# A change to a kernel

A Trainium2 kernel in Tile. Each change is traced through the code before it is run; then its result is given, and at the end why.

## The inputs

From the reference program:

~~~python
D_MODEL = 1024
BATCH = 1
SEQ = 512
DEPTH = 1
DEC_BATCH = 8
DEC_SEQ = 4
PAST_LEN = 4096
PAGE_SIZE = 128
N_META = 16
N_HEADS = 8
QK_NOPE_DIM = 64
QK_ROPE_DIM = 32
V_HEAD_DIM = 64
Q_RANK = 256
KV_RANK = 256
CONV_CH = 512
CONV_WIDTH = 31
D_FF = 2816
ROPE_THETA = 10000.0
EPS = 1e-6
Q_BLOCK = 128
ATTN_WIDTH = N_HEADS * V_HEAD_DIM
MIX_WIDTH = ATTN_WIDTH + CONV_CH
Q_HEAD_DIM = QK_NOPE_DIM + QK_ROPE_DIM
IN_COLS = Q_RANK + KV_RANK + QK_ROPE_DIM + 2 * CONV_CH
SOFTMAX_SCALE = Q_HEAD_DIM ** -0.5
kernel_name = "hybrid_mla_conformer_conv_step"
_first_inputs = setup_inputs
_narrow_inputs = setup_inputs
~~~

The reference program's inputs, by name, type and shape:

~~~text
x_prompt: float32 [1, 512, 1024]
x_sample: float32 [8, 4, 1024]
cache_kv_latent: float32 [1, 320, 128, 256]
cache_k_rope: float32 [1, 320, 128, 32]
state_conv: float32 [1, 8, 30, 512]
page_table: int32 [8, 32]
meta_tokens: float32 [16, 1024]
ffn1_norm: float32 [1, 1024]
ffn1_w_gate: float32 [1, 1024, 2816]
ffn1_w_up: float32 [1, 1024, 2816]
ffn1_w_down: float32 [1, 2816, 1024]
mix_norm: float32 [1, 1024]
w_in: float32 [1, 1024, 1568]
q_norm: float32 [1, 256]
w_uq: float32 [1, 256, 768]
kv_norm: float32 [1, 256]
w_uk: float32 [1, 256, 8, 64]
w_uv: float32 [1, 256, 8, 64]
conv_w: float32 [1, 31, 512]
conv_b: float32 [1, 512]
conv_ln_g: float32 [1, 512]
conv_ln_b: float32 [1, 512]
attn_grp_norm: float32 [1, 512]
conv_grp_norm: float32 [1, 512]
w_out: float32 [1, 1024, 1024]
ffn2_norm: float32 [1, 1024]
ffn2_w_gate: float32 [1, 1024, 2816]
ffn2_w_up: float32 [1, 1024, 2816]
ffn2_w_down: float32 [1, 2816, 1024]
final_norm: float32 [1024]
~~~

## The kernel

This version passes the check below. Parts that the changes do not touch are left out, as marked.

~~~python
from contextlib import ExitStack
import concourse.bass as bass
import concourse.tile as tile
from concourse import mybir
from concourse._compat import with_exitstack
F32 = mybir.dt.float32
F32R = mybir.dt.float32r
I32 = mybir.dt.int32
AF = mybir.ActivationFunctionType
ALU = mybir.AluOpType
AX = mybir.AxisListType
D = 1024
KD = 8
FF = 2816
NF = 22
GROUPS = (8, 7, 7)
PLAIN1 = 5
PLAIN = 4
NP = 528
NS = 32
T = NP + NS
H2 = T // 2
HP2 = NP // 2
META = 16
NQ = T - META
HQ = NQ // 2
S0 = NQ - NS
H = 8
QT = 128
CW = 31
EPS = 1e-6
SCALE = 96.0 ** -0.5
NPOOL = 320
NEG = -1.0e30
PAD = CW - 1 - META
SEG = PAD + NP
GL = SEG + 8 * (CW - 1 + 4)
NORM0 = 15.5
NORM_LAT = 2.2
RS_LAT = 4.05
LAT_LAT = 1.5
SC_LAT = 4.41
PT_LAT = 0.82
US_LAT = 4.96
UP_LAT = 0.5
CS_LAT = 1.73
CN_LAT = 8.16
AN_LAT = 3.71
TAP_PACE = 1.05
CN_WAIT = 8.0
PAGE_TIME = 6.62
AHEAD = 3
NEW_AT = 12
WORKERS = 2
PAGE_LAT = 2.04
WEIGHT_TIME = 0.0
LAST_W = 30
STEPS = "q0k1plr23ue4567"
PLAN = [c for c in STEPS if c not in "pe"]
QS_LAT = 1.23
QN_LAT = 2.12
QL_LAT = 0.96
QB_LAT = 1.7
QSPLIT = 10
BANKS = dict(mm=4, sa=2, nr=1, cv=1)
BANK_OF = dict(mm="mm", nr="nr", sa="sa", pr="mm", cv="cv")
ENDS = [0, 0, 0, 1, 0, 0, 0, 0, 1, 1, 1, 1, 1, 1, 1, 1]
C_ID = 0
C_MASK = C_ID + 128
C_SMASK = C_MASK + 128
C_END = C_SMASK + 64
P_F1 = 0
P_MIX = 8
P_Q = 16
P_KV = 18
P_AG = 20
P_CG = 24
P_F2 = 28
P_FIN = 36
P_CB = 44
P_LG = 48
P_LB = 52
P_CWT = 56
P_END = P_CWT + 4 * CW
def v2(ap):
    return ap.rearrange("p (a b) -> p a b", a=2)
# ... lines 87 to 116 left out
):
    nc = tc.nc
    PS = bass.MemoryType.PSUM
    const = ctx.enter_context(tc.tile_pool(name="const", bufs=1))
    arena = ctx.enter_context(tc.tile_pool(name="arena", bufs=8))
    tmp = ctx.enter_context(tc.tile_pool(name="tmp", bufs=8))
    wpool = ctx.enter_context(tc.tile_pool(name="wpool", bufs=3))
    small = ctx.enter_context(tc.tile_pool(name="small", bufs=2))
    dram = ctx.enter_context(tc.tile_pool(name="dram", bufs=1, space=bass.MemoryType.DRAM))
    ps_s = ctx.enter_context(tc.tile_pool(name="ps_s", bufs=1, space=PS))
    slots = {"hq": 4, "x": 8, "y": 8, "z": 5, "w": 4, "g": 4}
    def U(tag, shape, dt=F32, name="u"):
        return arena.tile(shape, dt, tag=tag, bufs=slots[tag], name=name)
    def Tm(shape=None, name="t"):
        return tmp.tile(shape or [128, T], F32, tag="t", bufs=10, name=name)
    def MM(name="mm", who="mm"):
        return [SS([128, 512], name, who) for _ in range(2)]
    turn = [t for t in BANKS for _ in range(BANKS[t])]
    def MF():
        out = []
        for _ in range(2):
            turn.append(turn.pop(0))
            out.append(ps_s.tile([128, 512], F32, tag=turn[-1], bufs=BANKS[turn[-1]], name="mm"))
        return out
    def halves(fn, dst, ps, *srcs, r=slice(0, 128), n=HQ):
        for a in range(2):
            c = slice(a * n, a * n + n)
            last = fn(dst[:, c], ps[a][r, 0:n], *(x[:, c] for x in srcs))
        return last.ins
    def SS(shape, name="ss", who="mm"):
        return ps_s.tile(shape, F32, tag=BANK_OF[who], bufs=BANKS[BANK_OF[who]], name=name)
    def v_mul(o, i, x):
        return nc.vector.tensor_tensor(out=o, in0=i, in1=x, op=ALU.mult)
    def s_copy(o, i):
        return nc.scalar.activation(out=o, in_=i, func=AF.Copy)
    def S1(name, n=1, who=""):
        return small.tile([128, n], F32, tag=f"s{n}{who if n == 1 else ''}", bufs={1: {"": 2, "a": 12}.get(who, 8), NS: 2, 256: 4}[n], name=name)
    cst = const.tile([128, C_END], F32, name="cst")
    par = const.tile([128, P_END], F32, name="par")
    ones_c = const.tile([128, 128], F32, name="ones_c")
    unit = const.tile([128, 128], F32R, name="unit")
    lowm = const.tile([128, 1], F32, name="lowm")
    hlb = const.tile([128, 4], F32, name="hlb")
    epsb = const.tile([128, 1], F32, name="epsb")
    pg_sb = const.tile([8, 32], I32, name="pg_sb")
    pr_sb = const.tile([128, 64], I32, name="pr_sb")
    ln_sb = const.tile([128, 1], I32, name="ln_sb")
    ident = cst[:, C_ID:C_ID + 128]
    def col(c):
        return par[:, c:c + 1]
    def behind(ins, *others):
        for o in others:
            if o is not None:
                tc.add_manual_dep(ins.ins, o.ins.name, mybir.DependencyInfo(
                    mybir.DependencyClass.NoSync, mybir.DependencyReason.DATA), reason="the order in which the products need them")
        return ins
    stream = []
    first_new = set()
    prepared = set()
    def add_w(ap, n):
        stream.append((ap, n))
    def add_ffn(gu, dn, apart=0, plain=NF, skip=0):
        f0 = 0
        for nf in GROUPS:
            for f in range(f0, f0 + nf):
                if f == plain:
                    first_new.add(len(stream))
                if skip <= f < plain < NF:
                    prepared.add(len(stream))
                add_w(gu[f], 2048 if f < plain else 0)
            for d in range(KD - (apart if f0 + nf == NF else 0)):
                add_w(dn[d, :, 128 * f0:128 * (f0 + nf)], 128 * nf)
            f0 += nf
# ... lines 190 to 197 left out
    add_w(w_uv_t, 1024)
    for d, e in [(d, 1) for d in range(KD)] + [(d, 0) for d in range(KD)]:
        add_w(w_out_t[d, :, 512 * e:512 * e + 512], 512)
    mixers = range(mixers[0], len(stream))
# ... lines 202 to 214 left out
    def w_dma(upto):
        while st["dma"] < min(upto, len(subs)):
            i, c0, n = subs[st["dma"]]
            if n == 0:
# ... lines 219 to 224 left out
                st["dma"] += 1
                continue
            t = wpool.tile([128, n], F32, tag="wr", bufs=3, name="wr")
            nc.sync.dma_start(out=t, in_=stream[i][0][:, c0:c0 + n])
# ... lines 229 to 231 left out
    def w_split(upto):
        while st["split"] < min(upto, len(subs)):
# ... lines 234 to 236 left out
            if n == 0:
                splits[j] = seven(*subs[j][0:2])
                st["split"] += 1
                w_dma(j + 8)
                continue
            raw = raws.pop(j)
            hi = wpool.tile([128, n], F32R, tag="wh", bufs=3, name="wh")
            lo = wpool.tile([128, n], F32R, tag="wl", bufs=3, name="wl")
            nc.scalar.activation(out=hi, in_=raw, func=AF.Copy)
            eng = nc.vector if subs[j][0] in prepared else nc.gpsimd
            eng.tensor_tensor(out=lo, in0=raw, in1=hi.bitcast(F32), op=ALU.subtract)
            splits[j] = (hi, lo)
            st["split"] += 1
            w_dma(j + (3 if subs[j][0] in mixers else 4))
    def seven(i, m):
# ... lines 252 to 254 left out
        hi = wpool.tile([128, 512], F32R, tag="wh", bufs=3, name="wh")
        lo = wpool.tile([128, 512], F32R, tag="wl", bufs=3, name="wl")
        nc.scalar.activation(out=hi, in_=w, func=AF.Copy)
        ordered = i in first_new or (i - 1 in first_new and m == 0)
        ins = nc.vector.tensor_tensor(out=lo, in0=w, in1=hi.bitcast(F32), op=ALU.subtract)
        if ordered:
            last_sum[0] = behind(ins, last_sum[0])
        if m == 0:
            raws[i, "s"] = U("y" if i in first_new else "x", [128, 512], F32, "ws")
        if m < 4:
            t = raws[i, "s"]
            out, x, y, op = [(t, a21, a22, ALU.add), (t, t, a11, ALU.subtract), (t, a12, t, ALU.subtract),
                             (a11, a11, a21, ALU.subtract)][m]
            ins = nc.vector.tensor_tensor(out=out, in0=x, in1=y, op=op)
            last_sum[0] = behind(ins, last_sum[0]) if ordered else ins
        if m == 3:
            raws.pop((i, "s"))
# ... lines 272 to 275 left out
        def __init__(self):
            self.i = st["use"]
            self.j = first_sub[self.i]
            st["use"] += 1
        def at(self, c, n=128):
            j = self.j + c // 512
            c %= 512
            w_split(j + 1)
            hi, lo = splits[j]
            return hi[:, c:c + n], lo[:, c:c + n]
        def product(self, m):
            w_split(self.j + m + 1)
            return splits[self.j + m]
        def spent(self, m):
            splits.pop(self.j + m)
            w_split(self.j + m + 4)
        def done(self, c):
            j = self.j + c // 512
            splits.pop(j)
            w_split(j + 4)
    def mm3(ps, wh, wl, xh, xl, n, first, last, m=128):
        for o, pairs in ((0, ((wh, xh), (wh, xl))), (1, ((wl, xh),))):
            for j, (w, x) in enumerate(pairs):
                for a in range(2):
                    nc.tensor.matmul(
                        out=ps[a][:m, 0:n],
                        lhsT=w,
                        rhs=x[:, a * n:(a + 1) * n],
                        start=first and o == 0 and j == 0,
                        stop=last and o == 1,
                    )
    class Ev:
        def __init__(self):
            self.at = None
            self.val = None
        def set(self, val=None, after=0.0):
            self.at = clock[0] + after
            self.val = val
        @property
        def ready(self):
            return self.at is not None and self.at <= clock[0]
    class Sleep:
        def __init__(self, us):
            self.us = us
# ... lines 320 to 323 left out
    def spawn(gen, prio):
        serial[0] += 1
        procs.append([prio, serial[0], clock[0], None, gen])
    def run():
        while procs:
            ready = []
            nxt = None
            for p in procs:
                if p[3] is not None:
                    if p[3].at is None:
                        continue
                    t = max(p[3].at, p[2])
                else:
                    t = p[2]
                if t <= clock[0]:
                    ready.append(p)
                elif nxt is None or t < nxt:
                    nxt = t
            if not ready:
                assert nxt is not None, "processes wait for each other"
                clock[0] = nxt
                continue
            p = min(ready, key=lambda q: (q[0], q[1]))
            p[3] = None
            try:
                y = next(p[4])
            except StopIteration:
                procs.remove(p)
                continue
            if isinstance(y, Ev):
                p[3] = y
            elif isinstance(y, Sleep):
                p[2] = clock[0] + y.us
            else:
                clock[0] += y
                p[2] = clock[0]
# ... lines 360 to 362 left out
    def rsqrt(ssums, oi, q, t0=0, site=0, scale=1.0, times=1.0):
        p1 = SS([128, q], "p1", "nr")
        for i, ssum in enumerate(ssums):
            for j in range(4):
                nc.tensor.matmul(
                    out=p1[32 * j:32 * j + 32, :], lhsT=ones_c[:, 0:32], rhs=ssum[:, t0 + q * j:t0 + q * j + q],
                    start=(i == 0), stop=(i == len(ssums) - 1), tile_position=(0, 32 * j),
                )
        scale *= (0.5, 2.0, 1.0)[oi]
        r = tmp.tile([128, 3, q], F32, tag="r", bufs=1, name="r")
        r0, r1, rx = (r[:, i] for i in range(3))
        if times != 1.0:
            newton3(p1, r0, r1, rx, scale, times)
        else:
            newton(p1, r0, r1, scale)
        nc.vector.tensor_copy(out=r1.bitcast(F32R), in_=r0)
        rr = tmp.tile([128, q], F32R, tag="rr", bufs=1, name="rr")
        last_rsqrt[0] = nc.vector.scalar_tensor_tensor(out=rr, in0=r1, scalar=lowm[:, 0:1], in1=r0, op0=ALU.mult, op1=ALU.add)
        return rr
    def newton3(p1, r0, r1, rx, scale=1.0, times=1.0):
        x = rx
        i = r1.bitcast(I32)
        nc.vector.tensor_scalar(out=x, in0=p1, scalar1=scale, scalar2=EPS, op0=ALU.mult, op1=ALU.add)
        nc.vector.tensor_scalar(out=i, in0=x.bitcast(I32), scalar1=1, scalar2=None, op0=ALU.logical_shift_right)
        nc.vector.tensor_scalar(out=r0.bitcast(I32), in0=i, scalar1=-1.0, scalar2=1597463007.0, op0=ALU.mult, op1=ALU.add)
        for n in range(3):
            f = times if n == 2 else 1.0
            nc.vector.tensor_tensor(out=r1, in0=x, in1=r0, op=ALU.mult)
            nc.vector.scalar_tensor_tensor(out=r1, in0=r1, scalar=-0.5 * f, in1=r0, op0=ALU.mult, op1=ALU.mult)
            nc.vector.scalar_tensor_tensor(out=r0, in0=r1, scalar=1.5 * f, in1=r0, op0=ALU.add, op1=ALU.mult)
    def newton(p1, r0, r1, scale=1.0):
        nc.scalar.activation(out=r0, in_=p1, func=AF.Sqrt, scale=scale, bias=epsb[:, 0:1])
        nc.vector.reciprocal(out=r0, in_=r0)
        nc.vector.scalar_tensor_tensor(out=r1, in0=p1, scalar=EPS / scale, in1=r0, op0=ALU.add, op1=ALU.mult)
        nc.vector.scalar_tensor_tensor(out=r1, in0=r1, scalar=-0.5 * scale, in1=r0, op0=ALU.mult, op1=ALU.mult)
        nc.vector.scalar_tensor_tensor(out=r0, in0=r1, scalar=1.5, in1=r0, op0=ALU.add, op1=ALU.mult)
    def warm(n):
        ps = SS([128, 128], "warm")
        for _ in range(n):
            nc.tensor.matmul(out=ps, lhsT=ones_c, rhs=ones_c, start=True, stop=True)
    def spread(rb, r0, site=0):
        q = r0.shape[-1]
        for j in range(4):
            r = slice(32 * j, 32 * j + 2)
            p2 = SS([128, q], "p2", "nr" if site in (2, 3) else ("cv", "sa", "sa", "nr")[j] if site in (1, 6, 7) else ("cv", "nr")[j % 2])
            nc.tensor.matmul(out=p2, lhsT=unit[r], rhs=r0[r], start=True, stop=True, tile_position=(32 * j, 0))
            if j % 2 == 0:
                nc.scalar.activation(out=rb[:, q * j:q * j + q], in_=p2, func=AF.Copy)
            else:
                nc.vector.tensor_copy(out=rb[:, q * j:q * j + q], in_=p2)
    def rsqrt_proc(get_ssum, oi, ev, n=NQ, site=0, scale=1.0, times=1.0):
        q = n // 4
        r0 = rsqrt(get_ssum(), oi, q, 0, site, scale, times)
        yield 0.3
        yield Sleep(RS_LAT)
        rb = tmp.tile([128, n], F32, tag="rb", bufs=2, name="rb")
        spread(rb, r0, site)
        yield 0.95
        ev.set(rb)
    def rsqrt_after(us, get_ssum, oi, n, site):
        ev = Ev()
        def norm():
            yield Sleep(us)
            yield from rsqrt_proc(get_ssum, oi, ev, n, site)
        spawn(norm(), 0)
        return ev
    def square(part, after=None):
        sq = Tm([128, part.shape[-1]], "sq")
        behind(nc.scalar.activation(out=sq, in_=part, func=AF.Square), after)
        return sq
    def accumulate(s, part, after=None, lo=None):
        sq = square(part, after)
        if s is not None:
            behind(nc.vector.tensor_tensor(out=sq, in0=s, in1=sq, op=ALU.add), lo)
        return sq
    hs = [None] * 4
    def hk(k):
        return hs[k // 2][:, k % 2]
    class Split:
        def __init__(self, gain, n):
            self.g = gain
            self.n = n
            self.x = [None] * KD
            self.ssum = None
            self.ev = None
        def feed(self, k, square=True):
            xk = U("x", [128, 2, self.n], F32R, "xs")
            fed = nc.scalar.activation(out=xk[:, 0], in_=hk(k), func=AF.Copy, scale=col(self.g + k))
            self.lo = nc.vector.scalar_tensor_tensor(
                out=xk[:, 1], in0=hk(k), scalar=col(self.g + k), in1=xk[:, 0].bitcast(F32), op0=ALU.mult, op1=ALU.subtract
            )
            self.x[k] = xk
            if square:
                self.square(k)
            return fed
        def square(self, k, after=None):
            self.ssum = accumulate(self.ssum, hk(k), after, self.lo if after is not None else None)
            if k == KD - 1 and self.g != P_FIN:
                self.ev = rsqrt_after(NORM0 if self.g == P_F1 else NORM_LAT, lambda: [self.ssum], 0, self.n, {P_F1: 0, P_MIX: 1, P_F2: 7}[self.g])
    class Evict:
        def __init__(self, ev, most=2):
            self.ev = ev
            self.most = most
            self.q = []
        def add(self, fn):
            self.q.append(fn)
            self.flush()
        def flush(self):
            if self.ev.ready:
                for fn in self.q:
                    fn()
                self.q = []
        def room(self):
            self.flush()
            if len(self.q) >= self.most:
                yield self.ev
                self.flush()
        def drain(self):
            if self.q:
                yield self.ev
                self.flush()
    anchors = []
    def late(inst):
        tc.add_manual_dep(inst.ins, (anchors.pop(0) if len(anchors) > 1 else anchors[0]).name, mybir.DependencyInfo(
            mybir.DependencyClass.Sync, mybir.DependencyReason.DATA), reason="not before the mixers come near")
        return inst
    class Combos:
        def __init__(self, xs):
            self.xs = xs
            self.n = xs.n // 2
            self.tag = "w" if xs.n == T else "hq"
            self.at = {}
            self.sums = [{} for _ in range(4)]
        def split(self, k, names, src, tag, after=None):
            t = U(tag, [128, 2, src.shape[-1]], F32R, "xc")
            nc.scalar.activation(out=t[:, 0], in_=src, func=AF.Copy)
            behind(nc.vector.tensor_tensor(out=t[:, 1], in0=src, in1=t[:, 0].bitcast(F32), op=ALU.subtract), after)
            for i, name in enumerate(names):
                c = slice(i * self.n, i * self.n + self.n)
                self.at[name, k] = t[:, 0, c], t[:, 1, c]
        def steps(self):
            n = self.n
            for k in range(4):
                x, sums = {}, self.sums[k]
                def norm(i, k=k, x=x):
                    x[i] = Tm([128, 2 * n], "xn")
                    nc.vector.scalar_tensor_tensor(out=x[i], in0=hk(k + 4 * i), scalar=col(self.xs.g + k + 4 * i),
                                                   in1=self.xs.ev.val, op0=ALU.mult, op1=ALU.mult)
                def add(i, j, a, b, op=ALU.subtract, x=x, sums=sums):
                    if i not in sums:
                        sums[i] = Tm([128, 2, n], "xt")
                    nc.vector.tensor_tensor(out=sums[i][:, j], in0=a(), in1=b(), op=op)
                def b(i, j, x=x):
                    return lambda: x[i][:, j * n:j * n + n]
                def t(i, j, sums=sums):
                    return lambda: sums[i][:, j]
# ... lines 519 to 527 left out
        def last(self, k, tag="x"):
            self.split(k, ["t3", "t4"], self.sums[k].pop(1).rearrange("p a b -> p (a b)"), tag, last_sum[0])
    def seven_unit(w, cb, n, hid):
        def bank():
            turn.append(turn.pop(0))
            return ps_s.tile([128, n], F32, tag=turn[-1], bufs=BANKS[turn[-1]], name="mm")
        def mm(m, ps, name, first):
            wh, wl = w.product(m)
            for k in range(4):
                xh, xl = cb.at[name, k]
                c = slice(128 * k, 128 * k + 128)
                for j, (w_, x) in enumerate(((wh, xh), (wh, xl), (wl, xh))):
                    nc.tensor.matmul(out=ps, lhsT=w_[:, c], rhs=x, start=first and k == 0 and j == 0, stop=k == 3 and j == 2,
                                     skip_group_check=True)
                yield 0.376
            w.spent(m)
        def snap(src):
            s = Tm([128, n], "sn")
            nc.scalar.activation(out=s, in_=src, func=AF.Copy)
            return s
        def add(out, a, b):
            nc.vector.tensor_tensor(out=out, in0=a, in1=b, op=ALU.add)
        b1, b2, b3 = bank(), bank(), bank()
        g = Tm([128, 2 * n], "gu")
        yield from mm(0, b1, "b11", True)
        s1 = snap(b1)
        yield from mm(1, b2, "t1", True)
        s5 = snap(b2)
        yield from mm(2, b1, "t2", False)
# ... lines 557 to 562 left out
        s5 = None
        yield from mm(5, b3, "b21", True)
        add(g[:, 0:n], b3, s1)
        s1 = b3 = None
        last_silu[0] = nc.scalar.activation(out=g, in_=g, func=AF.Silu)
        yield from mm(6, b1, "t4", False)
        hv = Tm([128, 2 * n], "hv")
        for a, ps in ((0, b1), (1, b2)):
            c = slice(a * n, a * n + n)
            nc.vector.tensor_tensor(out=hv[:, c], in0=g[:, c], in1=ps, op=ALU.mult)
        x = U("y", [128, 2, 2 * n], F32R, "hid")
        nc.scalar.activation(out=x[:, 0], in_=hv, func=AF.Copy)
        behind(nc.vector.tensor_tensor(out=x[:, 1], in0=hv, in1=x[:, 0].bitcast(F32), op=ALU.subtract), last_sum[0])
        hid.append(x)
    def ffn(xs, hook, tail=None, plain=NF):
# ... lines 578 to 583 left out
        for gi, nf in enumerate(GROUPS):
            hid = []
            for f in range(nf):
                f_all += 1
                if f_all > plain:
                    yield from ev.drain()
                    xs.x = None
                    yield from seven_unit(Weights(), cb, n, hid)
                    continue
                gu = []
                w = Weights()
                pair = [MF()]
                for kh in range(2):
                    for j in range(2):
# ... lines 598 to 600 left out
                        for k in range(4 * kh, 4 * kh + 4):
                            mm3(pair[j], *w.at(1024 * kh + 512 * j + 128 * (k % 4)), xs.x[k][:, 0], xs.x[k][:, 1], n,
                                k == 0, k == KD - 1)
                            yield 0.715
                            ev.flush()
                            if plain < NF and xs.ev.ready:
                                if cb is None:
                                    cb = Combos(xs)
                                    steps = cb.steps()
                                if k % 3 < 2 and (step := next(steps, None)) is not None:
                                    step()
                                if f_all == plain and kh == 1 and j == 0 and k > 4:
                                    cb.last(k - 4, "x")
                        w.done(1024 * kh + 512 * j)
                    if f_all == plain:
                        for k in range(4 * kh, 4 * kh + 4):
                            xs.x[k] = None
                def evict(pair=pair, gu=gu, w=w):
                    for j in range(2):
                        t = Tm([128, 2 * n], "gu")
                        halves(v_mul, t, pair[j], xs.ev.val, n=n)
                        if j == 0:
                            last_silu[0] = nc.scalar.activation(out=t, in_=t, func=AF.Silu)
                        gu.append(t)
                    x = U("y", [128, 2, 2 * n], F32R, "hid")
                    hv = Tm([128, 2 * n], "hv")
                    nc.vector.tensor_tensor(out=hv, in0=gu[0], in1=gu[1], op=ALU.mult)
                    nc.scalar.activation(out=x[:, 0], in_=hv, func=AF.Copy)
                    eng = nc.vector if w.i in prepared else nc.gpsimd
                    eng.tensor_tensor(out=x[:, 1], in0=hv, in1=x[:, 0].bitcast(F32), op=ALU.subtract)
                    hid.append(x)
                ev.add(evict)
            yield from ev.drain()
            if gi == len(GROUPS) - 1:
                xs.x = cb = None
                table = nc.scalar.activation(out=S1("first"), in_=epsb, func=AF.Sqrt)
                tc.add_manual_dep(table.ins, last_silu[0].ins.name, mybir.DependencyInfo(
                    mybir.DependencyClass.NoSync, mybir.DependencyReason.DATA), reason="not before the last table is done with")
            for d in range(KD):
                if tail is not None and gi == len(GROUPS) - 1:
                    if d == 0:
                        ends = tail.load(128 * nf)
                    elif d == KD - 2:
                        yield from tail.run(ends, hid)
                        break
                ps = MF()
                w = Weights()
                for i in range(nf):
                    mm3(ps, *w.at(128 * i), hid[i][:, 0], hid[i][:, 1], n, i == 0, i == nf - 1)
                    if i % 4 == 3 or i == nf - 1:
                        w.done(128 * i)
                    yield 0.715
                last = halves(lambda o, i, x: nc.vector.scalar_tensor_tensor(
                    out=o, in0=i, scalar=0.5, in1=x, op0=ALU.mult, op1=ALU.add), hk(d), ps, hk(d), n=n)
                if gi > 0 and xs.n == T:
                    anchors.append(last)
                if gi == len(GROUPS) - 1:
                    hook(d)
    def proj(src, m=128, t0=0):
        w = Weights()
        ps = MM()
        for k in range(KD):
            mm3(ps, *w.at(m * k, m), src.x[k][:, 0, t0:T], src.x[k][:, 1, t0:T], (T - t0) // 2, k == 0, k == KD - 1, m)
            if (m * k + m) % 512 == 0:
                w.done(m * k)
            if k < KD - 1:
                yield 0.715
        return ps
    def latent_tile(src, ev, c, j, t0=0):
        yield from ev.room()
        ps = yield from proj(src, 128, t0)
        ev.add(lambda: halves(v_mul, c[:, j], ps, src.ev.val[:, t0:T], n=(T - t0) // 2))
        yield 0.715
    def latent_finish(c, gain, done):
        s = [square(c[:, j]) for j in range(2)]
        yield Sleep(LAT_LAT)
        ev = Ev()
        n = c.shape[-1]
        yield from rsqrt_proc(lambda: s, 1, ev, n, 2 if gain == P_Q else 3)
        s = None
        hi = U("z", [128, 2, n], F32R, "lh")
        lo = U("z", [128, 2, n], F32R, "ll")
        for j in range(2):
            nc.vector.scalar_tensor_tensor(
                out=c[:, j], in0=c[:, j], scalar=col(gain + j), in1=ev.val, op0=ALU.mult, op1=ALU.mult
            )
            nc.scalar.activation(out=hi[:, j], in_=c[:, j], func=AF.Copy)
            nc.vector.tensor_tensor(out=lo[:, j], in0=c[:, j], in1=hi[:, j].bitcast(F32), op=ALU.subtract)
        done.set((hi, lo), 4.0)
# ... lines 690 to 695 left out
    def acc(ct):
        return acc2[ct // 2][:, ct % 2]
    zs = []
    def conv_half(src, ev, j):
        yield from ev.room()
        ps = yield from proj(src)
        def evict():
            z = Tm(name="z")
            if j == 1:
                halves(v_mul, z, ps, src.ev.val, n=H2)
                nc.scalar.activation(out=z, in_=z, func=AF.Tanh, scale=0.5)
            else:
                halves(lambda o, i, x: nc.vector.scalar_tensor_tensor(out=o, in0=i, scalar=0.5, in1=x, op0=ALU.mult, op1=ALU.mult),
                       z, ps, src.ev.val, n=H2)
            zs.append(z)
        ev.add(evict)
        yield 0.715
    def conv_gate(ev, ct):
        yield from ev.drain()
        g = U("g", [128, GL], F32, "glu")
        seg = g[:, SEG:GL].rearrange("p (b s) -> p b s", b=8)
        nc.gpsimd.memset(g[:, 0:PAD], 0.0)
        late(nc.sync.dma_start(out=seg[:, :, 0:CW - 1], in_=state_t[:, ct]))
        nc.vector.scalar_tensor_tensor(
# ... lines 720 to 730 left out
    def scaled(a, gain, r, out=None):
        out = a if out is None else out
        nc.vector.scalar_tensor_tensor(out=out, in0=a, scalar=col(gain), in1=r, op0=ALU.mult, op1=ALU.mult)
        return out
    def split(a, eng, tag):
        o = U(tag, [128, 2, NQ], F32R, "mix")
        nc.scalar.activation(out=o[:, 0], in_=a, func=AF.Copy)
        eng.tensor_tensor(out=o[:, 1], in0=a, in1=o[:, 0].bitcast(F32), op=ALU.subtract)
        return o[:, 0], o[:, 1]
    def conv_proc():
        last_tap = None
        for ct in range(4):
# ... lines 743 to 750 left out
            for b in range(0, 8, 4):
                x = seg[:, b:b + 4, 0:4]
                x = bass.AP(tensor=x.tensor, offset=x.offset, ap=[*x.ap, [1, CW]])
                t = Tm([128, 4, 4, CW], "win")
                nc.gpsimd.tensor_tensor(out=t, in0=x, in1=taps.unsqueeze(1).unsqueeze(1).to_broadcast([128, 4, 4, CW]),
                                        op=ALU.mult)
                nc.vector.tensor_reduce(out=asm[:, b:b + 4], in_=t, op=ALU.add, axis=AX.X)
                t = None
            nc.vector.tensor_scalar(out=a[:, S0:NQ], in0=a[:, S0:NQ], scalar1=col(P_CB + ct), scalar2=None, op0=ALU.add)
            ps = SS([128, S0], "cacc", "cv")
            for tp in range(CW):
                w = col(P_CWT + ct * CW + tp)
                if tp == 0:
                    first_tap = nc.vector.tensor_scalar(out=ps, in0=g[:, 0:S0], scalar1=w, scalar2=col(P_CB + ct),
                                                        op0=ALU.mult, op1=ALU.add)
                    if last_tap is not None:
                        tc.add_manual_dep(first_tap.ins, last_tap.ins.name, mybir.DependencyInfo(
# ... lines 768 to 771 left out
                yield Sleep(TAP_PACE)
            nc.scalar.activation(out=a[:, 0:S0], in_=ps, func=AF.Copy)
            ps = None
            glu[ct] = None
            conv_sum(ct)
        spawn(conv_tail(), 0)
    def conv_sum(ct):
        if ct == 1:
            csum[0] = U("g", [128, NQ], F32, "cs")
            nc.gpsimd.tensor_tensor(out=csum[0], in0=acc(0), in1=acc(1), op=ALU.add)
        elif ct > 1:
            nc.gpsimd.tensor_tensor(out=csum[0], in0=csum[0], in1=acc(ct), op=ALU.add)
# ... lines 784 to 821 left out
    qlat = const.tile([128, 2, 2, 128], F32, name="qlat")
    qbd = const.tile([128, 2, 128], F32, name="qbd")
    kr = const.tile([64, T], F32, name="kr")
# ... lines 825 to 827 left out
    ccs = const.tile([128, 2, NS], F32, name="ccs")
    ot = [None, None]
    o_acc = [const.tile([128, 256], F32, name=f"o_acc{g}") for g in range(2)]
# ... lines 831 to 833 left out
    NCHUNK = 16
    last_page = [None]
    def load_chunk(i, after=None):
# ... lines 837 to 839 left out
        rope = small.tile([128, 2, 128], F32, tag="rope", bufs=AHEAD + 1, name="rope")
        tiles = [U("w" if i % 3 == 0 and i <= LAST_W else "y", [128, 2, 512], F32, "page") for _ in range(4)]
        for pg in range(2):
# ... lines 843 to 854 left out
            for b in range(4):
                last_page[0] = nc.sync.dma_start(out=tiles[b][:, pg], in_=pool_c[bass.ds(vals[b], 1)].rearrange("o p c -> p (o c)")).ins
                if after is not None and pg == 0:
                    tc.add_manual_dep(last_page[0], after.name, mybir.DependencyInfo(mybir.DependencyClass.Sync, mybir.DependencyReason.DATA), reason="slots")
# ... lines 859 to 880 left out
        rope, tiles, _ = chunks[i]
# ... lines 882 to 891 left out
    def chunk_pt(p):
        pt = SS([128, 2, 128], "pt", "sa")
        for pg in range(2):
            nc.tensor.transpose(out=pt[:, pg], in_=p[:, 128 * pg:128 * pg + 128], identity=ident)
        pts = S1("pts", 256)
        nc.scalar.activation(out=pts, in_=pt.rearrange("p a b -> p (a b)"), func=AF.Copy)
        return pts
    def chunk_pv(i, pts, al):
        g = i // NCHUNK
        _, tiles, _ = chunks.pop(i)
# ... lines 902 to 911 left out
    def add_o(g, ob, al):
        if al is None:
            nc.vector.tensor_copy(out=o_acc[g], in_=ob)
        else:
            nc.vector.scalar_tensor_tensor(out=o_acc[g], in0=o_acc[g], scalar=al[:, 0:1], in1=ob, op0=ALU.mult, op1=ALU.add)
# ... lines 917 to 936 left out
    def sample_end(g, done):
        rl = S1("rl", 1, "a")
        nc.vector.reciprocal(out=rl, in_=l_run[g])
        nc.vector.tensor_scalar(out=o_acc[g], in0=o_acc[g], scalar1=rl[:, 0:1], scalar2=None, op0=ALU.mult)
        yield Sleep(1.2)
        ps = SS([128, 2, 128], "ot", "sa")
        for kk in range(2):
            nc.tensor.transpose(out=ps[:, kk], in_=o_acc[g][:, 128 * kk:128 * kk + 128], identity=ident)
        ot[g] = Tm([128, 2, 128], "ot")
        nc.scalar.activation(out=ot[g], in_=ps, func=AF.Copy)
        yield 0.45
        done.set(None, 0.8)
# ... lines 949 to 1009 left out
    at = [None, None]
    kp, vt = [None] * 4, [None] * 3
    def keys(j):
        return (0, META) if j == 0 else (META + QT * (j - 1), QT)
    def v_of(j, hd):
        r = slice(32 * (hd % 2), 32 * (hd % 2) + META) if j == 0 else slice(0, QT)
        c = 64 * (hd // 2) if j == 0 else 64 * hd
        return vt[j // 2][r, j % 2, c:c + 64]
# ... lines 1018 to 1054 left out
    def unit_scores(i, qp, p, t):
        nk = META + QT * (t + 1)
        out = []
        rl = small.tile([QT, 2, 64], F32, tag=f"dgl{i}", bufs=1, name="rl")
# ... lines 1059 to 1111 left out
    def unit_pv(p, t, ptss, rl):
        if at[p // 2] is None:
            at[p // 2] = U("z", [128, 2, NQ], F32, "at")
        ps = SS([128, QT], "po", "pr")
        for j in range(t + 2):
            for o in range(2):
                nc.tensor.matmul(out=ps[64 * o:64 * o + 64], lhsT=v_of(j, 2 * p + o),
                                 rhs=ptss[0][32 * o:32 * o + META] if j == 0 else ptss[1][o][:, j - 1],
                                 start=(j == 0), stop=(j == t + 1), tile_position=(32 * o if j == 0 else 0, 64 * o))
        nc.vector.tensor_tensor(out=at[p // 2][:, p % 2, QT * t:QT * t + QT], in0=ps, in1=rl, op=ALU.mult)
# ... lines 1122 to 1135 left out
    hscr = dram.tile([128, KD, NQ], F32, name="hscr")
    def main():
# ... lines 1138 to 1178 left out
        def queries():
            qc = lat["q"] = U("z", [128, 2, NQ], F32, "qc")
            for j in range(2):
                yield from latent_tile(mix, ev, qc, j, META)
            yield from ev.drain()
            spawn(sample_latent(qc[:, :, S0:NQ]), 0)
            for i in range(1, AHEAD):
                load_chunk(i)
# ... lines 1187 to 1239 left out
        def latents(j):
            if j == 0:
                lat["c"] = U("z", [128, 2, T], F32, "cc")
            yield from latent_tile(mix, ev, lat["c"], j)
        def prompt_latent():
            yield from ev.drain()
            spawn(latent_finish(lat.pop("q")[:, :, 0:S0], P_Q, q_ev), 0)
        def rotary():
            yield from ev.room()
            ps = yield from proj(mix, 64)
            yield 0.715
            ta, tb, t0 = Tm(name="ta"), Tm(name="tb"), Tm(name="t0")
            halves(v_mul, t0[0:64], ps, mix.ev.val[0:64], r=slice(0, 64), n=H2)
            nc.vector.tensor_tensor(out=ta[32:64], in0=t0[0:32], in1=sinT[0:32], op=ALU.mult)
            nc.vector.tensor_tensor(out=tb[32:64], in0=t0[32:64], in1=cosT[32:64], op=ALU.mult)
            nc.vector.tensor_tensor(out=kr[32:64], in0=ta[32:64], in1=tb[32:64], op=ALU.add)
            nc.vector.tensor_copy(out=krs, in_=kr[32:64, NP:T])
            nc.sync.dma_start(out=kr_t, in_=kr[32:64])
        qp = []
        def prompt_queries():
            for _ in range(4):
                qp.append(U("hq", [128, 2, S0], F32, "qp"))
                nc.gpsimd.memset(qp[-1][0:32, 1], 0.0)
            if not q_ev.ready:
                yield q_ev
# ... lines 1265 to 1267 left out
            def uq(w, c0):
                ps = MM()
                for k in range(2):
                    mm3(ps, *w.at(512 * k + c0), qh[:, k], ql[:, k], n, k == 0, k == 1)
                return ps
# ... lines 1273 to 1281 left out
            for j in range(2):
                ps = uq(w, 128 * j)
                t1 = Tm([128, S0], "t1")
                halves(v_mul, t1, ps, cosT[:, META:NP], n=n)
                yield 1.35
                ps = uq(w, 256 + 128 * j)
                t2 = Tm([128, S0], "t2")
                halves(v_mul, t2, ps, sinT[:, META:NP], n=n)
                for i in range(4):
                    hd = 4 * j + i
                    r0 = slice(32 * i, 32 * i + 32)
                    dst = qp[hd // 2][64:96, 0] if hd % 2 == 0 else qp[hd // 2][32:64, 1]
                    nc.gpsimd.tensor_tensor(out=dst, in0=t1[r0], in1=t2[r0], op=ALU.add)
                yield 1.35
            w.done(0)
            w.done(512)
        def latents_end():
            yield from ev.drain()
            spawn(latent_finish(lat["c"], P_KV, c_ev), 0)
            spawn(latents_out(), 0)
        def latents_out():
# ... lines 1303 to 1305 left out
            for j in range(2):
                nc.sync.dma_start(out=kv_t[:, j], in_=cc[:, j])
            ps = SS([32, 256], "cn")
            for kk in range(2):
                nc.tensor.transpose(out=ps[:, 128 * kk:128 * kk + 128], in_=cc[:, kk, NP:T], identity=ident)
            nc.vector.tensor_copy(out=cn, in_=ps)
            nc.vector.tensor_copy(out=ccs, in_=cc[:, :, NP:T])
# ... lines 1313 to 1335 left out
        def attn_norm():
            for e in p_done + [s_done]:
                yield e
            s = [square(at[j // 2][:, j % 2]) for j in range(4)]
            yield Sleep(AN_LAT)
            ev = Ev()
            yield from rsqrt_proc(lambda: s, 2, ev, site=6)
            s = None
            for j in range(4):
                mix_a.append(split(scaled(at[j // 2][:, j % 2], P_AG + j, ev.val), nc.vector, "y"))
            at[0] = at[1] = None
            a_ev.set(None, 2.0)
        spawn(attn_norm(), 0)
        def out_half(parts):
            ps = MM()
            w = Weights()
            for i in range(4):
                mm3(ps, *w.at(128 * i), *parts[i], HQ, i == 0, i == 3)
                if i == 3:
                    w.done(0)
                yield 0.715
            halves(lambda o, i, x: nc.vector.tensor_tensor(out=o, in0=i, in1=x, op=ALU.add), hk(d), ps, hk(d))
        yield conv_done
        yield w_free
        for j in range(4):
            hs[j] = U("w", [128, 2, NQ], F32, "h")
            nc.sync.dma_start(out=hs[j], in_=hscr[:, 2 * j:2 * j + 2, :])
        for d in range(KD):
            yield from out_half(conv_out)
        yield a_ev
        f2 = Split(P_F2, NQ)
        for d in range(KD):
            yield from out_half(mix_a)
            f2.feed(d)
        for i in range(4):
            conv_out[i] = None
        mix_a.clear()
        qp.clear()
        cosT = sinT = None
        fin = Split(P_FIN, NQ)
        class Tail:
            def load(self, n):
                raw = [U("x", [128, n], F32, "er") for _ in range(2)]
                out = []
                for i in range(2):
                    nc.sync.dma_start(out=raw[i], in_=f2_d[KD - 2 + i, :, 128 * NF - n:])
                for i in range(2):
                    hi, lo = U("x", [128, n], F32R, "eh"), U("x", [128, n], F32R, "el")
                    nc.scalar.activation(out=hi, in_=raw[i], func=AF.Copy)
                    nc.gpsimd.tensor_tensor(out=lo, in0=raw[i], in1=hi.bitcast(F32), op=ALU.subtract)
                    out.append((hi, lo))
                return out
            def run(self, ends, hid):
                hg = Tm([128, 2, HQ], "hg"), U("x", [128, 3, HQ], F32, "hg")
                for a in range(2):
                    for k in range(2):
                        nc.scalar.activation(out=hg[a][:, k], in_=hk(k)[:, a * HQ:a * HQ + HQ], func=AF.Copy, scale=col(P_FIN + k))
                ps = [[SS([128, HQ], "mm") for _ in range(2)] for _ in range(2)]
                steps = [self.norm(a, ps[a], hg[a]) for a in range(2)]
                nf = len(hid)
                for a in range(2):
                    for i in range(2):
                        wh, wl = ends[i]
                        for f in range(nf):
                            w = slice(128 * f, 128 * f + 128)
                            for j, (w_, x) in enumerate(((wh, 0), (wh, 1), (wl, 0))):
                                nc.tensor.matmul(out=ps[a][i], lhsT=w_[:, w], rhs=hid[f][:, x, a * HQ:(a + 1) * HQ],
                                                 start=(f == 0 and j == 0), stop=(f == nf - 1 and j == 2))
                            if a == 1 and (i, f) in ((0, 4), (1, 3)):
                                next(steps[0])
                            yield 0.36
                        h = hk(KD - 2 + i)[:, a * HQ:a * HQ + HQ]
                        nc.vector.scalar_tensor_tensor(out=h, in0=ps[a][i], scalar=0.5, in1=h, op0=ALU.mult, op1=ALU.add)
                        sq = Tm([128, HQ], "sq")
                        nc.scalar.activation(out=sq, in_=h, func=AF.Square)
                        self.sq = getattr(self, "sq", []) + [sq]
                        if a == 1 and i == 0:
                            nc.scalar.activation(out=hg[1][:, 2], in_=h, func=AF.Copy, scale=col(P_FIN + KD - 2))
                for a in ENDS:
                    next(steps[a], None)
            def norm(self, a, ps, hg):
                c = slice(a * HQ, a * HQ + HQ)
                r0 = rsqrt([fin.ssum[:, c]] + self.sq[2 * a:2 * a + 2], 0, HQ // 4)
                yield
                rb = Tm([128, HQ], "rb")
                spread(rb, r0)
                y = Tm([128, 2, HQ], "y")
                nc.gpsimd.tensor_tensor(out=y, in0=hg[:, 0:2], in1=rb.unsqueeze(1).to_broadcast([128, 2, HQ]), op=ALU.mult)
                nc.scalar.dma_start(out=y_t[:, 0:2, c], in_=y)
                yield
                for k in range(2, KD):
                    if k % 2 == 0:
                        y = Tm([128, 2, HQ], "y")
                    if k == 6 and a == 1:
                        nc.gpsimd.tensor_tensor(out=y[:, 0], in0=hg[:, 2], in1=rb, op=ALU.mult)
                        yield
                        continue
                    ins = nc.vector.scalar_tensor_tensor(out=y[:, k % 2], in0=hk(k)[:, c], scalar=col(P_FIN + k), in1=rb,
                                                         op0=ALU.mult, op1=ALU.mult)
                    if a == 0 and k >= 4:
                        tc.add_manual_dep(ins.ins, last_rsqrt[0].ins.name, mybir.DependencyInfo(
                            mybir.DependencyClass.NoSync, mybir.DependencyReason.DATA), reason="the last norm comes first")
                    if k % 2 == 1:
                        nc.sync.dma_start(out=y_t[:, k - 1:k + 1, c], in_=y)
                    yield
        yield from ffn(f2, fin.square, Tail(), PLAIN)
    nc.vector.memset(ones_c, 1.0 / 512)
    warm(14)
    nc.vector.memset(epsb, EPS)
    first = S1("first")
    nc.scalar.activation(out=first, in_=epsb, func=AF.Sqrt)
    nc.sync.dma_start(out=par, in_=params)
    nc.vector.tensor_scalar(out=unit, in0=ones_c, scalar1=512.0, scalar2=None, op0=ALU.mult)
    nc.vector.memset(lowm, -1.0)
    for j in range(4):
        nc.vector.memset(lowm[32 * j:32 * j + 1], 0.0)
    nc.vector.tensor_scalar(out=hlb, in0=par[:, P_LB:P_LB + 4], scalar1=0.5, scalar2=None, op0=ALU.mult)
    spawn(main(), 5)
    run()
_OUT_SHAPES = [(128, KD, NQ), (128, 2, T), (32, T), (128, 4, CW - 1), (128, 4, 8, CW - 1)]
def _constants():
    import numpy as np
    c = np.zeros((128, C_END), np.float32)
    c[:, C_ID:C_ID + 128] = np.eye(128, dtype=np.float32)
    half = 16
    inv = np.float32(10000.0) ** (-np.arange(half, dtype=np.float32) / np.float32(half))
    pos = np.concatenate([np.arange(NP), np.tile(4096 + np.arange(4), 8)]).astype(np.float32)
    ang = (pos[None, :] * inv[:, None]).astype(np.float32)
    cos, sin = np.cos(ang), np.sin(ang)
    rot = np.stack([np.tile(np.concatenate([cos, cos]), (4, 1)), np.tile(np.concatenate([-sin, sin]), (4, 1))], axis=1)
    i = np.arange(128)
    c[:, C_MASK:C_MASK + 128] = np.where(i[None, :] <= i[:, None], 0.0, NEG)
    row_b, row_s = i // 32, i % 4
    t = np.arange(NS)
    for g in range(2):
        ok = (t[None, :] // 4 == (4 * g + row_b)[:, None]) & (t[None, :] % 4 <= row_s[:, None])
        c[:, C_SMASK + NS * g:C_SMASK + NS * g + NS] = np.where(ok, 0.0, NEG)
    return c, rot
def _layout(inputs):
    import numpy as np
    a = {k: np.asarray(v) for k, v in inputs.items()}
    def rows(w, n):
        return w.reshape(n, 128, -1).transpose(1, 0, 2)
    def vec(v):
        return v.reshape(-1, 128).T
    consts, rot = _constants()
    x = np.concatenate([a["meta_tokens"], a["x_prompt"][0], a["x_sample"].reshape(NS, D)])
    out = {"x_t": x.T.reshape(KD, 128, T).transpose(1, 0, 2), "consts": consts, "rope_t": rot}
    par = [vec(a["ffn1_norm"][0]), vec(a["mix_norm"][0]), vec(a["q_norm"][0]), vec(a["kv_norm"][0]),
           vec(a["attn_grp_norm"][0]), vec(a["conv_grp_norm"][0]), vec(a["ffn2_norm"][0]), vec(a["final_norm"]),
# ... lines 1486 to 1488 left out
    for n in ("1", "2"):
        gu = np.stack([a[f"ffn{n}_w_gate"][0], a[f"ffn{n}_w_up"][0]])
        gu = gu.reshape(2, KD, 128, NF, 128).transpose(3, 0, 2, 1, 4)
        gu = gu.reshape(NF, 2, 128, 2, 512).transpose(0, 2, 3, 1, 4)
        out[f"f{n}_gu"] = gu.reshape(NF, 128, 2048)
        dn = a[f"ffn{n}_w_down"][0].reshape(NF, 128, KD, 128).transpose(2, 1, 0, 3)
        out[f"f{n}_d"] = dn.reshape(KD, 128, NF * 128)
    w_in = a["w_in"][0]
    swap = np.r_[16:32, 0:16]
    order = [w_in[:, 0:128], w_in[:, 128:256], w_in[:, 256:384], w_in[:, 384:512]]
    for ct in range(4):
        order += [w_in[:, 544 + 128 * ct:672 + 128 * ct], w_in[:, 1056 + 128 * ct:1184 + 128 * ct]]
    out["w_in_t"] = np.stack([rows(w, KD).reshape(128, KD * 128) for w in order])
    wr = w_in[:, 512:544]
    out["w_r_t"] = rows(np.concatenate([wr[:, swap], wr], axis=1), KD).reshape(128, KD * 64)
    uq = a["w_uq"][0].reshape(256, H, 96)
    nope = uq[:, :, 0:64].reshape(256, 512)
# ... lines 1506 to 1511 left out
    out["w_uv_t"] = rows(a["w_uv"][0].reshape(256, 512), 2).reshape(128, 1024)
    out["w_out_t"] = a["w_out"][0].reshape(KD, 128, KD, 128).transpose(2, 1, 0, 3).reshape(KD, 128, KD * 128)
    c = a["cache_kv_latent"][0]
    ct = c.transpose(0, 2, 1).reshape(NPOOL, 2, 128, 128).transpose(0, 2, 1, 3).reshape(NPOOL, 128, 256)
# ... lines 1516 to 1524 left out
_INS = ["x_t", "consts", "rope_t", "params", "f1_gu", "f1_d", "f2_gu", "f2_d", "w_in_t", "w_r_t", "w_uq_t", "w_uk_t", "w_ukT",
        "w_uv_t", "w_out_t", "pool_c", "pool_r", "state_t", "pages", "pages_rep", "lane"]
def kernel(**inputs):
# ... lines 1528 to 1533 left out
    for name in _INS:
        arrays[f"in_{name}"] = laid[name]
        args.append(nc.dram_tensor(f"in_{name}", laid[name].shape, mybir.dt.from_np(laid[name].dtype), kind="ExternalInput").ap())
    for i, shape in enumerate(_OUT_SHAPES):
        args.append(nc.dram_tensor(f"out_{i}", shape, F32, kind="ExternalOutput").ap())
    with tile.TileContext(nc, schedule_with_timeline_sim=True) as tc:
        kernel_body(tc, *args)
    r = run_bass_kernel_spmd(nc, [arrays], core_ids=[0])
# ... lines 1542 to 1552 left out
~~~

## The check

Each version is built for the chip and then run in the instruction-level simulator with its race detector on. The run must end, and the outputs must be finite and agree with the reference within bounds. A version can fail by a data race, a semaphore race, a deadlock, NaN or inf, wrong values, a read of memory that it has not written, or a refusal by the build. The simulator fills memory that was never written with NaN and refuses most reads of bytes that still belong to an earlier tile. Tile gives a tile its slot at its first write; tiles of one tag take their slots in the order in which the code first writes them, while other ready work may be reordered; a deadlock over slots is found when the kernel is built.

## Change 1, to the kernel above

~~~diff
--- before.py
+++ after.py
@@ -156,6 +156,7 @@
     ones_c = const.tile([128, 128], F32, name="ones_c")
     unit = const.tile([128, 128], F32R, name="unit")
     lowm = const.tile([128, 1], F32, name="lowm")
+    quad = const.tile([128, 4], F32, name="quad")
     hlb = const.tile([128, 4], F32, name="hlb")
     epsb = const.tile([128, 1], F32, name="epsb")
     pg_sb = const.tile([8, 32], I32, name="pg_sb")
@@ -410,6 +411,14 @@
                 nc.scalar.activation(out=rb[:, q * j:q * j + q], in_=p2, func=AF.Copy)
             else:
                 nc.vector.tensor_copy(out=rb[:, q * j:q * j + q], in_=p2)
+    def spread_once(r0):
+        q = r0.shape[-1]
+        rd = tmp.tile([128, 4, q], F32R, tag="t", bufs=10, name="rd")
+        nc.vector.tensor_tensor(out=rd, in0=r0.bitcast(F32).unsqueeze(1).to_broadcast([128, 4, q]),
+                                in1=quad.unsqueeze(2).to_broadcast([128, 4, q]), op=ALU.mult)
+        p2 = SS([128, 4 * q], "p2", "nr")
+        nc.tensor.matmul(out=p2, lhsT=unit, rhs=rd.rearrange("p j q -> p (j q)"), start=True, stop=True)
+        return p2
     def rsqrt_proc(get_ssum, oi, ev, n=NQ, site=0, scale=1.0, times=1.0):
         q = n // 4
         r0 = rsqrt(get_ssum(), oi, q, 0, site, scale, times)
@@ -638,7 +647,7 @@
                     mybir.DependencyClass.NoSync, mybir.DependencyReason.DATA), reason="not before the last table is done with")
             for d in range(KD):
                 if tail is not None and gi == len(GROUPS) - 1:
-                    if d == 0:
+                    if d == 2:
                         ends = tail.load(128 * nf)
                     elif d == KD - 2:
                         yield from tail.run(ends, hid)
@@ -1386,7 +1395,7 @@
                     out.append((hi, lo))
                 return out
             def run(self, ends, hid):
-                hg = Tm([128, 2, HQ], "hg"), U("x", [128, 3, HQ], F32, "hg")
+                hg = [Tm([128, 2, HQ], "hg") for _ in range(2)]
                 for a in range(2):
                     for k in range(2):
                         nc.scalar.activation(out=hg[a][:, k], in_=hk(k)[:, a * HQ:a * HQ + HQ], func=AF.Copy, scale=col(P_FIN + k))
@@ -1409,16 +1418,15 @@
                         sq = Tm([128, HQ], "sq")
                         nc.scalar.activation(out=sq, in_=h, func=AF.Square)
                         self.sq = getattr(self, "sq", []) + [sq]
-                        if a == 1 and i == 0:
-                            nc.scalar.activation(out=hg[1][:, 2], in_=h, func=AF.Copy, scale=col(P_FIN + KD - 2))
                 for a in ENDS:
                     next(steps[a], None)
             def norm(self, a, ps, hg):
                 c = slice(a * HQ, a * HQ + HQ)
                 r0 = rsqrt([fin.ssum[:, c]] + self.sq[2 * a:2 * a + 2], 0, HQ // 4)
                 yield
+                p2 = spread_once(r0)
                 rb = Tm([128, HQ], "rb")
-                spread(rb, r0)
+                nc.scalar.activation(out=rb, in_=p2, func=AF.Copy)
                 y = Tm([128, 2, HQ], "y")
                 nc.gpsimd.tensor_tensor(out=y, in0=hg[:, 0:2], in1=rb.unsqueeze(1).to_broadcast([128, 2, HQ]), op=ALU.mult)
                 nc.scalar.dma_start(out=y_t[:, 0:2, c], in_=y)
@@ -1426,11 +1434,7 @@
                 for k in range(2, KD):
                     if k % 2 == 0:
                         y = Tm([128, 2, HQ], "y")
-                    if k == 6 and a == 1:
-                        nc.gpsimd.tensor_tensor(out=y[:, 0], in0=hg[:, 2], in1=rb, op=ALU.mult)
-                        yield
-                        continue
-                    ins = nc.vector.scalar_tensor_tensor(out=y[:, k % 2], in0=hk(k)[:, c], scalar=col(P_FIN + k), in1=rb,
+                    ins = nc.vector.scalar_tensor_tensor(out=y[:, k % 2], in0=hk(k)[:, c], scalar=col(P_FIN + k), in1=p2,
                                                          op0=ALU.mult, op1=ALU.mult)
                     if a == 0 and k >= 4:
                         tc.add_manual_dep(ins.ins, last_rsqrt[0].ins.name, mybir.DependencyInfo(
@@ -1447,8 +1451,10 @@
     nc.sync.dma_start(out=par, in_=params)
     nc.vector.tensor_scalar(out=unit, in0=ones_c, scalar1=512.0, scalar2=None, op0=ALU.mult)
     nc.vector.memset(lowm, -1.0)
+    nc.vector.memset(quad, 0.0)
     for j in range(4):
         nc.vector.memset(lowm[32 * j:32 * j + 1], 0.0)
+        nc.vector.memset(quad[32 * j:32 * j + 2, j:j + 1], 1.0)
     nc.vector.tensor_scalar(out=hlb, in0=par[:, P_LB:P_LB + 4], scalar1=0.5, scalar2=None, op0=ALU.mult)
     spawn(main(), 5)
     run()
~~~

### Trace

1. The diff in order.
 - `quad`: a new const tile [128, 4] F32, 16 bytes per partition.
 - `spread_once`: a new tile `rd` [128, 4, q] F32R in tag "t" (10 slots), a `tensor_tensor` on VectorE, a new PSUM tile `p2` [128, 4q] in tag "nr", and one matmul.
 - `tail.load` moves from d == 0 to d == 2. Its six tiles use tag "x" (8 slots).
 - `hg`: both tiles are now `Tm([128, 2, HQ])` in tag "t". The "x" tile and its third plane are gone.
 - `run`: the copy into `hg[1][:, 2]` is removed.
 - `norm`: `spread(rb, r0)` becomes `p2 = spread_once(r0)` plus a ScalarE copy to `rb`. The GpSimd case k == 6, a == 1 is removed. The vector products read `in1=p2` instead of `rb`.
 - Set-up: memsets of `quad`.

2. Who writes `quad` before its first read? `nc.vector.memset(quad, 0.0)` covers all 128 rows. The loop then writes rows 32j and 32j+1 of column j, starting at partitions 0, 32, 64 and 96. Both are traced before `run()`, so every byte is written under that name.

3. Are the values of `spread_once` right? With HQ = 272, q = 68 and `rd` is [128, 4, 68]. `rr` is r1·lowm + r0. Row 32j has lowm 0 and gives the rounded r0; row 32j+1 has lowm -1 and gives the remainder. All 128 rows of `rr` are written, because the four matmuls of `rsqrt` fill rows 32j to 32j+31 of `p1`. `quad` keeps rows 32j and 32j+1 in block j and zeroes the others. `unit` is 512 · 1/512 = 1, so column 68j+c of `p2` is the sum of the two rows of quadrant j, on every partition. That is what `spread` built in four pieces, so the values hold.

4. Operand legality. The moving operand is 272 wide and the output is 1088 bytes, under one 2 KiB bank. `rd` is written as F32R by VectorE. The `scalar_tensor_tensor` takes `hk(k)` from SBUF and `p2` from PSUM; the Trainium skill's PSUM page allows VectorE at most one PSUM tensor input, and there is exactly one. GpSimd still reads `rb`, not `p2`, so it stays off PSUM. Legal as printed.

5. Space. `rd` has 272 floats and each `hg` 544, against the 560 of `Tm()`, so tag "t" does not grow. `quad` adds 32 bytes, its 16 padded to 32. Slots of tag "t" near the spread of a = 0: two `hg`, `fin.ssum`, three `sq`, `rd`, `rb` and `y` make 9 of 10. This closes.

6. Does the moved `tail.load` come before its use? `ends` is bound at d == 2 and used at d == KD - 2 = 6. The trips d = 2 to 5 go on to `Weights()` as before. Two `raw` and four `hi`/`lo` tiles make 6 of 8 "x" slots, after `xs.x = cb = None`. `Tail.load` takes nothing from the weight stream. Closed. The removed `hg[1][:, 2]` had one reader, which is removed too; k == 6 now reads `hk(6)`, written by the product just before its `sq`.

7. How long does `p2` live, and what else needs its bank? `BANKS = dict(mm=4, sa=2, nr=1, cv=1)`, so "nr" has one slot. In `rsqrt`, `p1 = SS([128, q], "p1", "nr")` takes that same slot. Before the change, a spread tile ended with its copy to `rb`. Now `p2` is read by the products for k = 2 to 7.

8. The generator calls by hand. For a = 0, the first `next(steps[0])` at (i, f) = (0, 4) runs `rsqrt`: `p1` takes "nr" and ends when Newton is through. The second, at (1, 3), runs `spread_once`: `p2` takes "nr" after that `p1`; then `rb`, `y` and the first store. After the loops, `ENDS = [0, 0, 0, 1, 0, 0, 0, 0, 1, ...]`:
 - ENDS[0]: a = 0, k = 2, reads `p2`.
 - ENDS[1]: k = 3, reads `p2`.
 - ENDS[2]: k = 4, reads `p2`; its manual edge names the `last_rsqrt[0]` of a = 0, already past.
 - ENDS[3] = 1: `steps[1]` runs `rsqrt` for a = 1. Its `p1` is a new tile of tag "nr", and its matmuls write it.
 - ENDS[4], [5], [6]: a = 0, k = 5, 6, 7, each reading the `p2` of a = 0.
 - ENDS[7]: the generator of a = 0 ends.

9. Can the `p1` of a = 1 get the slot? Its first matmul needs "nr" free. The tile there is the `p2` of a = 0, which is released only when all its accessors are done, and those include the products k = 5, 6 and 7, written later. Could those products simply be moved ahead of `rsqrt`? For a = 0 and k >= 4 the code adds a manual edge to `last_rsqrt[0].ins.name`. At ENDS[4] to [6], `last_rsqrt[0]` has been set again by ENDS[3], in `last_rsqrt[0] = nc.vector.scalar_tensor_tensor(out=rr, ...)` of a = 1. So these products must come after the last instruction of that `rsqrt`.

10. The loop closes. The matmul of `p1` (a = 1) waits for `p2` (a = 0) to be released; the release waits for products 5, 6 and 7; each is put behind the `rr` of a = 1; `rr` depends through `newton` on `p1`. No second "nr" slot exists and no reordering breaks this, because each edge is a data dependence, a slot or the explicit edge. Before the change products 5 to 7 read `rb` in SBUF, so the same edge held no bank.

11. The other half: for a = 1 no manual edge is added and no later "nr" tile follows its `p2`, so nothing more arises there.

12. Weighing. Values, operands, initialisation and SBUF space close. The cycle over the single "nr" slot is certain on every schedule and is met while the kernel is being built, before any output exists. The forecast is a deadlock over slots.

Verdict before the run: it deadlocks (chance of passing: 3 in 100).

### Result

The version deadlocked.

~~~text
DeadlockException: Deadlock detected!
Tile p1_15244 (needed by I-15245, InstMatmult from kernel.py::368) is waiting for a slot of tag 'nr' of pool 'ps_s' (bufs=1); all of that tag's slots are held by p2_15219.
If the tiles on a line above must be live at the same time, raise bufs= for their tag or give some of them another tag.
  line 1545, in kernel: with tile.TileContext(nc, schedule_with_timeline_sim=True) as tc:
~~~

## Trying a fix

Step 10 already found the fault: p1_15244 at kernel.py::368 is the second half's sum in `rsqrt`, and p2_15219 is the first half's spread holding the only 'nr' slot. `p2` needs another bank; "cv" served the old `spread` here.

~~~diff
--- before.py
+++ after.py
@@ -417,5 +417,5 @@
         nc.vector.tensor_tensor(out=rd, in0=r0.bitcast(F32).unsqueeze(1).to_broadcast([128, 4, q]),
                                 in1=quad.unsqueeze(2).to_broadcast([128, 4, q]), op=ALU.mult)
-        p2 = SS([128, 4 * q], "p2", "nr")
+        p2 = SS([128, 4 * q], "p2", "cv")
         nc.tensor.matmul(out=p2, lhsT=unit, rhs=rd.rearrange("p j q -> p (j q)"), start=True, stop=True)
         return p2
~~~

With `p2` in "cv", the second `p1` waits only for the first `p1`, so its `rr` can precede products 5 to 7. The second `p2` is first written at ENDS[8], after product 7 of the first half, so one "cv" slot serves both in turn. Tag "t" stays within 10 slots: two `hg`, the sum, four `sq`, `rb` and two `y`. The remaining risk is a hold in left-out lines or a fault that the deadlock hid. Chance of passing: 88 in 100.

The patched version passed the check.

The build now orders every instruction, and the outputs pass; the patched version was not run on a chip. It cures the fault and keeps the whole change. With one "cv" slot the second `p2` must wait for product 7 of the first half; "sa", with two slots, is another place. "waits only for the first `p1`" holds for the slot; the matmuls of the second `p1` also wait for their sums.

## Why change 1 failed

The rule is that a slot is freed only after its tile's last reader, so a tile whose last reader is ordered behind the next tile of a one-slot tag closes a cycle. It comes from the message and the code together. In the kernel before the change the products read `rb` in SBUF, and each spread tile ended at its copy, so the edge to `last_rsqrt[0]` held no bank.

On a chip. The build stops while the instructions are being ordered, so no program exists and nothing reaches a chip.

The trace in hindsight. The forecast was right. Step 10 decided it, built on the calls of step 8 and the edge of step 9; recounted, the third entry of `ENDS` is k = 4 and the fourth starts `rsqrt` of a = 1, as written. The pass of the patched version, which keeps `rd`, `quad`, the PSUM operand and the later `tail.load`, bears out the closings of steps 2 to 6 in the simulator.

To carry over. When a change makes later instructions read a PSUM tile directly instead of its SBUF copy, list the tile's new last reader and any manual edge on it, and check whether a later tile of the same tag that needs its slot must be written before that reader.
